# Layer-0 seven-product up projection and its token-operand generator reworked, with a weight-stream limit, one-ahead loads for the row modulation, and retuned side-work rates

A Trainium2 kernel in Tile, reviewed for correctness before it was run.

## The reference

~~~python
import jax, jax.numpy as jnp
from jax import lax
import numpy as np
D_MODEL = 1024
BATCH = 1
SEQ = 512
DEPTH = 2
GRID_W = 64
CTX_LEN = 256
N_MOD = 6
EPS = 1e-6
D_CONV = 512
CONV_K = 31
ATT_HEADS = 8
ATT_KV_HEADS = 2
ATT_HD = 64
ATT_GROUPS = ATT_HEADS // ATT_KV_HEADS
ROPE_THETA = 10000.0
Q_BLOCK = 128
RET_HEADS = 8
RET_DK = 64
RET_DV = 64
RET_CHUNK = 128
D_FF = 2816
FFN_K = 3
N_BRANCH = 3
IN_SIZES = (2 * D_CONV, ATT_HEADS * ATT_HD, ATT_KV_HEADS * ATT_HD, ATT_KV_HEADS * ATT_HD,
            RET_HEADS * RET_DK, RET_HEADS * RET_DK, RET_HEADS * RET_DV, RET_HEADS * RET_DV,
            N_BRANCH * D_MODEL)
IN_COLS = sum(IN_SIZES)
IN_SPLITS = tuple(sum(IN_SIZES[:i + 1]) for i in range(len(IN_SIZES) - 1))
kernel_name = "hybrid_conv_gqa_retention_dit_block"
def rms_norm(x, g):
    xf = x.astype(jnp.float32)
    y = xf * lax.rsqrt(jnp.mean(xf * xf, axis=-1, keepdims=True) + EPS)
    return (y * g.astype(jnp.float32)).astype(x.dtype)
def layer_norm(x, g, b):
    xf = x.astype(jnp.float32)
    mu = jnp.mean(xf, axis=-1, keepdims=True)
    xc = xf - mu
    y = xc * lax.rsqrt(jnp.mean(xc * xc, axis=-1, keepdims=True) + EPS)
    return (y * g.astype(jnp.float32) + b.astype(jnp.float32)).astype(x.dtype)
def modulate(h, shift, scale):
    return h * (1.0 + scale) + shift
def heads(t, n):
    return t.reshape(t.shape[:-1] + (n, t.shape[-1] // n))
def dwconv(x, w, b):
    k = w.shape[0]
    pad = k // 2
    y = lax.conv_general_dilated(x, w[:, None, :].astype(x.dtype), (1,), [(pad, pad)],
                                 dimension_numbers=('NWC', 'WIO', 'NWC'),
                                 feature_group_count=x.shape[-1])
    return y + b.astype(x.dtype)
def axial_rope_tables(seq_len):
    rows = seq_len // GRID_W
    row = jnp.repeat(jnp.arange(rows, dtype=jnp.float32), GRID_W)
    col = jnp.tile(jnp.arange(GRID_W, dtype=jnp.float32), rows)
    n_freq = ATT_HD // 4
    inv = ROPE_THETA ** (-jnp.arange(n_freq, dtype=jnp.float32) / n_freq)
    ang_r = row[:, None] * inv[None, :]
    ang_c = col[:, None] * inv[None, :]
    return (jnp.cos(ang_r), jnp.sin(ang_r), jnp.cos(ang_c), jnp.sin(ang_c))
def _rotate(x, cos, sin):
    half = x.shape[-1] // 2
    x1, x2 = x[..., :half], x[..., half:]
    cs, sn = cos[None, :, None, :], sin[None, :, None, :]
    return jnp.concatenate([x1 * cs - x2 * sn, x2 * cs + x1 * sn], axis=-1)
def apply_axial_rope(x, tabs):
    cos_r, sin_r, cos_c, sin_c = tabs
    half = ATT_HD // 2
    xf = x.astype(jnp.float32)
    out = jnp.concatenate([_rotate(xf[..., :half], cos_r, sin_r),
                           _rotate(xf[..., half:], cos_c, sin_c)], axis=-1)
    return out.astype(x.dtype)
def gqa_attend(q, k, v):
    b, lq = q.shape[:2]
    qg = q.reshape(b, lq, ATT_KV_HEADS, ATT_GROUPS, ATT_HD)
    s = jnp.einsum('bqkgd,bskd->bkgqs', qg, k).astype(jnp.float32) * (ATT_HD ** -0.5)
    p = jax.nn.softmax(s, axis=-1).astype(v.dtype)
    o = jnp.einsum('bkgqs,bskd->bqkgd', p, v)
    return o.reshape(b, lq, ATT_HEADS * ATT_HD)
def latent_attention(q, k_lat, v_lat, k_ctx, v_ctx):
    b, l = q.shape[:2]
    k_all = jnp.concatenate([k_ctx, k_lat], axis=1)
    v_all = jnp.concatenate([v_ctx, v_lat], axis=1)
    nb = l // Q_BLOCK
    qb = q.reshape(b, nb, Q_BLOCK, ATT_HEADS, ATT_HD).swapaxes(0, 1)
    o = lax.map(lambda qi: gqa_attend(qi, k_all, v_all), qb)
    return o.swapaxes(0, 1).reshape(b, l, ATT_HEADS * ATT_HD)
def retention_scan(q, k, v, log_gamma, s0):
    dt = v.dtype
    q, k, v = q.astype(jnp.float32), k.astype(jnp.float32), v.astype(jnp.float32)
    log_gamma = log_gamma.astype(jnp.float32)
    b, l, h, _ = q.shape
    dv = v.shape[-1]
    n = l // RET_CHUNK
    def to_chunks(a):
        return a.reshape(b, n, RET_CHUNK, h, a.shape[-1]).transpose(1, 0, 2, 3, 4)
    idx = jnp.arange(RET_CHUNK, dtype=jnp.float32)
    rel = idx[:, None] - idx[None, :]
    lower = rel >= 0
    decay_in = jnp.where(lower[None], jnp.exp(jnp.where(lower, rel, 0.0)[None] * log_gamma[:, None, None]), 0.0)
    q_dec = jnp.exp((idx + 1.0)[:, None] * log_gamma[None, :])
    k_dec = jnp.exp((RET_CHUNK - 1.0 - idx)[:, None] * log_gamma[None, :])
    chunk_dec = jnp.exp(RET_CHUNK * log_gamma)
    def step(state, inp):
        qc, kc, vc = inp
        inner = jnp.einsum('bihd,bjhd->bhij', qc, kc) * decay_in
        o = (jnp.einsum('bhij,bjhe->bihe', inner, vc)
             + jnp.einsum('bihd,bhde->bihe', qc * q_dec[:, :, None], state))
        state = state * chunk_dec[:, None, None] + jnp.einsum('bjhd,bjhe->bhde', kc * k_dec[:, :, None], vc)
        return state, o
    state, o = lax.scan(step, s0.astype(jnp.float32), (to_chunks(q), to_chunks(k), to_chunks(v)))
    o = o.transpose(1, 0, 2, 3, 4).reshape(b, l, h, dv)
    return o.astype(dt), state
def bidir_retention(q, k, v, q_c, k_c, v_c, log_gamma):
    b = q.shape[0]
    s0 = jnp.zeros((b, RET_HEADS, RET_DK, RET_DV), jnp.float32)
    flip = lambda a: a[:, ::-1]
    o_cf, s_f = retention_scan(q_c, k_c, v_c, log_gamma[0], s0)
    o_cb, s_b = retention_scan(flip(q_c), flip(k_c), flip(v_c), log_gamma[1], s0)
    o_lf, _ = retention_scan(q, k, v, log_gamma[0], s_f)
    o_lb, _ = retention_scan(flip(q), flip(k), flip(v), log_gamma[1], s_b)
    return o_lf + flip(o_lb), o_cf + flip(o_cb)
def retention_output(o, gate, g):
    of = o.astype(jnp.float32)
    mu = jnp.mean(of, axis=-1, keepdims=True)
    oc = of - mu
    y = oc * lax.rsqrt(jnp.mean(oc * oc, axis=-1, keepdims=True) + EPS)
    y = y.reshape(o.shape[:2] + (RET_HEADS * RET_DV,)) * g.astype(jnp.float32)
    return y.astype(o.dtype) * jax.nn.silu(gate)
def conv_module(glu_in, dw_w, dw_b, ln_g, ln_b):
    a, bg = jnp.split(glu_in, 2, axis=-1)
    u = dwconv(a * jax.nn.sigmoid(bg), dw_w, dw_b)
    return jax.nn.silu(layer_norm(u, ln_g, ln_b))
def merge_branches(gates, a, att, ret, w_pa, w_pb, w_pc):
    ga, gb, gc = jnp.split(jax.nn.sigmoid(gates), N_BRANCH, axis=-1)
    return ga * (a @ w_pa) + gb * (att @ w_pb) + gc * (ret @ w_pc)
def conv_ffn(h, w_up, dw_w, dw_b, w_down):
    gt, val = jnp.split(h @ w_up, 2, axis=-1)
    gt = dwconv(gt, dw_w, dw_b)
    return (jax.nn.silu(gt) * val) @ w_down
def setup_inputs(seed: int = 0) -> dict:
    key = jax.random.key(seed)
    ks = jax.random.split(key, 32)
    f32 = jnp.float32
    nrm = lambda k, shape, s: jax.random.normal(k, shape, f32) * s
    base_logit = jnp.log(2.0 ** (5.0 + jnp.arange(RET_HEADS, dtype=f32)) - 1.0)
    return {
        "x": nrm(ks[0], (BATCH, SEQ, D_MODEL), 1.0),
        "c": nrm(ks[1], (BATCH, D_MODEL), 1.0),
        "ctx": nrm(ks[2], (BATCH, CTX_LEN, D_MODEL), 1.0),
        "c_ctx": nrm(ks[3], (D_MODEL,), 1.0),
        "w_ada": nrm(ks[4], (DEPTH, D_MODEL, N_MOD * D_MODEL), 0.5 * D_MODEL ** -0.5),
        "b_ada": nrm(ks[5], (DEPTH, N_MOD * D_MODEL), 0.02),
        "norm1_g": 1.0 + nrm(ks[6], (DEPTH, D_MODEL), 0.02),
        "w_in": nrm(ks[7], (DEPTH, D_MODEL, IN_COLS), D_MODEL ** -0.5),
        "b_in": nrm(ks[8], (DEPTH, IN_COLS), 0.02),
        "conv_dw_w": nrm(ks[9], (DEPTH, CONV_K, D_CONV), CONV_K ** -0.5),
        "conv_dw_b": nrm(ks[10], (DEPTH, D_CONV), 0.02),
        "conv_ln_g": 1.0 + nrm(ks[11], (DEPTH, D_CONV), 0.02),
        "conv_ln_b": nrm(ks[12], (DEPTH, D_CONV), 0.02),
        "q_norm_g": 1.0 + nrm(ks[13], (DEPTH, ATT_HD), 0.02),
        "k_norm_g": 1.0 + nrm(ks[14], (DEPTH, ATT_HD), 0.02),
        "ret_decay_logit": base_logit[None, None, :] + nrm(ks[15], (DEPTH, 2, RET_HEADS), 0.1),
        "ret_gn_g": 1.0 + nrm(ks[16], (DEPTH, RET_HEADS * RET_DV), 0.02),
        "w_pa": nrm(ks[17], (DEPTH, D_CONV, D_MODEL), D_CONV ** -0.5),
        "w_pb": nrm(ks[18], (DEPTH, ATT_HEADS * ATT_HD, D_MODEL), (ATT_HEADS * ATT_HD) ** -0.5),
        "w_pc": nrm(ks[19], (DEPTH, RET_HEADS * RET_DV, D_MODEL), (RET_HEADS * RET_DV) ** -0.5),
        "w_out": nrm(ks[20], (DEPTH, D_MODEL, D_MODEL), D_MODEL ** -0.5),
        "norm2_g": 1.0 + nrm(ks[21], (DEPTH, D_MODEL), 0.02),
        "w_up": nrm(ks[22], (DEPTH, D_MODEL, 2 * D_FF), D_MODEL ** -0.5),
        "ffn_dw_w": nrm(ks[23], (DEPTH, FFN_K, D_FF), FFN_K ** -0.5),
        "ffn_dw_b": nrm(ks[24], (DEPTH, D_FF), 0.02),
        "w_down": nrm(ks[25], (DEPTH, D_FF, D_MODEL), D_FF ** -0.5),
        "final_norm_g": 1.0 + nrm(ks[26], (D_MODEL,), 0.02),
    }
def reference(x, c, ctx, c_ctx, w_ada, b_ada, norm1_g, w_in, b_in, conv_dw_w, conv_dw_b,
              conv_ln_g, conv_ln_b, q_norm_g, k_norm_g, ret_decay_logit, ret_gn_g,
              w_pa, w_pb, w_pc, w_out, norm2_g, w_up, ffn_dw_w, ffn_dw_b, w_down, final_norm_g):
    seq_len = x.shape[1]
    rope = axial_rope_tables(seq_len)
    xc = ctx
    silu_c = jax.nn.silu(c)
    silu_cc = jax.nn.silu(c_ctx)
    for l in range(DEPTH):
        last = l == DEPTH - 1
        mod_l = (silu_c @ w_ada[l] + b_ada[l])[:, None, :]
        mod_c = silu_cc @ w_ada[l] + b_ada[l]
        sh1, sc1, g1, sh2, sc2, g2 = jnp.split(mod_l, N_MOD, axis=-1)
        csh1, csc1, cg1, csh2, csc2, cg2 = jnp.split(mod_c, N_MOD, axis=-1)
        h = modulate(rms_norm(x, norm1_g[l]), sh1, sc1)
        hc = modulate(rms_norm(xc, norm1_g[l]), csh1, csc1)
        glu, q, k, v, rq, rk, rv, rg, gates = jnp.split(h @ w_in[l] + b_in[l], IN_SPLITS, axis=-1)
        glu_c, q_c, k_c, v_c, rq_c, rk_c, rv_c, rg_c, gates_c = jnp.split(hc @ w_in[l] + b_in[l], IN_SPLITS, axis=-1)
        a = conv_module(glu, conv_dw_w[l], conv_dw_b[l], conv_ln_g[l], conv_ln_b[l])
        q = apply_axial_rope(rms_norm(heads(q, ATT_HEADS), q_norm_g[l]), rope)
        k = apply_axial_rope(rms_norm(heads(k, ATT_KV_HEADS), k_norm_g[l]), rope)
        v = heads(v, ATT_KV_HEADS)
        k_c = rms_norm(heads(k_c, ATT_KV_HEADS), k_norm_g[l])
        v_c = heads(v_c, ATT_KV_HEADS)
        att = latent_attention(q, k, v, k_c, v_c)
        log_gamma = jax.nn.log_sigmoid(ret_decay_logit[l].astype(jnp.float32))
        scale_k = RET_DK ** -0.5
        ret, ret_c = bidir_retention(heads(rq, RET_HEADS), heads(rk, RET_HEADS) * scale_k, heads(rv, RET_HEADS),
                                     heads(rq_c, RET_HEADS), heads(rk_c, RET_HEADS) * scale_k, heads(rv_c, RET_HEADS),
                                     log_gamma)
        ret = retention_output(ret, rg, ret_gn_g[l])
        y = merge_branches(gates, a, att, ret, w_pa[l], w_pb[l], w_pc[l]) @ w_out[l]
        x = x + g1 * y
        if not last:
            a_c = conv_module(glu_c, conv_dw_w[l], conv_dw_b[l], conv_ln_g[l], conv_ln_b[l])
            q_c = rms_norm(heads(q_c, ATT_HEADS), q_norm_g[l])
            att_c = gqa_attend(q_c, k_c, v_c)
            ret_c = retention_output(ret_c, rg_c, ret_gn_g[l])
            y_c = merge_branches(gates_c, a_c, att_c, ret_c, w_pa[l], w_pb[l], w_pc[l]) @ w_out[l]
            xc = xc + cg1 * y_c
        x = x + g2 * conv_ffn(modulate(rms_norm(x, norm2_g[l]), sh2, sc2),
                              w_up[l], ffn_dw_w[l], ffn_dw_b[l], w_down[l])
        if not last:
            xc = xc + cg2 * conv_ffn(modulate(rms_norm(xc, norm2_g[l]), csh2, csc2),
                                     w_up[l], ffn_dw_w[l], ffn_dw_b[l], w_down[l])
    return rms_norm(x, final_norm_g)
_drawn_inputs = setup_inputs
def setup_inputs(seed=0):
    import zlib
    import numpy as np
    out = dict(_drawn_inputs(seed))
    spreads = {}
    factors = {'norm1_g': 7.945,
     'b_in': 4.466,
     'conv_dw_b': 51.087,
     'conv_ln_g': 64.0,
     'conv_ln_b': 64.0,
     'q_norm_g': 8.0,
     'k_norm_g': 8.0,
     'ret_gn_g': 8.0,
     'norm2_g': 6.129,
     'ffn_dw_b': 8.0,
     'final_norm_g': 7.761}
    for name, (base, spread) in spreads.items():
        noise = np.random.default_rng([zlib.crc32(name.encode()), seed]).standard_normal(out[name].shape)
        drawn = base * np.exp(spread * noise) if base else spread * noise
        out[name] = __import__('jax').numpy.asarray(drawn.astype(out[name].dtype))
    for name, factor in factors.items():
        out[name] = (out[name] * factor).astype(out[name].dtype)
    return out
~~~

## The kernel before

This version passed the check below.

Parts that the change does not touch are left out, as marked.

~~~python
from contextlib import ExitStack, contextmanager
import numpy as np
import concourse.bass as bass
import concourse.tile as tile
from concourse import mybir
F32 = mybir.dt.float32
F32R = mybir.dt.float32r
AF = mybir.ActivationFunctionType
ALU = mybir.AluOpType
AX = mybir.AxisListType
PSUM = bass.MemoryType.PSUM
P = 128
D = 1024
KC = D // P
SEQ = 512
CTX = 256
TALL = SEQ + CTX
DEPTH = 2
EPS = 1e-6
CONV_K = 31
DFF = 2816
NFF = DFF // P
SUB = 1024
NUP = 74
NSUB = 140
START = ((0, 256, 2), (256, 256, 0), (512, 256, 4), (768, 256, 0))
ND = 4
RAWB, RAWS = 2, 6
WB = 4
NSLOT = 45
ORDER = ('K Q0 R0 Q1 A R1 G0 C G1 G2 G3 P0 P1 P2 P3 T T T T',
         'K Q0 Q1 R0 A G0 C R1 G1 G2 G3 P0 P1 P2 P3 T T T T T T')
ATT_LEAD, RET_LEAD = (3, 2), (1, 1)
ATTR, RETR, CONVR, ADAR = (1.0, 1.0), (1.4, 1.6), (0.4, 0.4), (0.06, 0.28, 0.4, 0.55)
QLAG = 2
HOLDO, HOLDD = (4, 4), (4, 6)
LEADO, LEADD, LEADB = 2, 2, ((0, 0, 0), (4, 0, 4))
FIRST = (1, 2)
RSPLIT = (2, 3)
EARLY = 6
FILL = 5
PEP, DVP, LATE = (4,), (2, 3), (5,)
NADA = 24 + 8 * len(PEP)
ROWS = 1552
V_BIN, V_N1, V_N2, V_CW, V_CB, V_LG, V_LB, V_GN, V_FW, V_FB, V_ADA, V_N = (
    0, 54, 62, 70, 194, 198, 202, 206, 210, 276, 298, 346)
R_Q, R_KV, R_RV, R_QG, R_QGP, R_KG, R_KGP, R_DEC = 0, 512, 768, 1280, 1344, 1408, 1472, 1536
C_ID, C_FOLD, C_BLK, C_MF, C_MB = 0, 128, 256, 384, 512
ALL = [(0, SEQ), (SEQ, CTX)]
LAT = [(0, SEQ)]
HALF = TALL // 2
EVEN = [(0, HALF), (HALF, HALF)]
Q = 4 * P
def even(segs):
    return EVEN if len(segs) > 1 else segs
def kinds(pts):
    for pt, o, c in pts:
        a = max(0, min(c, SEQ - o))
        if a:
            yield pt[:, :a], o, a
        if a < c:
            yield pt[:, a:c], o + a, c - a
def spans(segs):
    for o, c in segs:
        a = max(0, min(c, SEQ - o))
        yield from [(o, a)] * (a > 0) + [(o + a, c - a)] * (a < c)
UPFIRST = 2
CUTS = ((0, 4), (4, 8), (8, 12), (12, 16), (16, NFF))
CUTAT = {5: 0, 9: 1, 13: 2, 17: 3}
def up_order():
    first = range(UPFIRST)
    out = [(n, c) for c in first for n in ("11", "12")] + [(n, c) for n in ("S2", "S1", "S3") for c in first]
    for c in range(UPFIRST - 1):
        out += [("22", c), ("S4", c)]
    for c in range(UPFIRST, NFF):
        out += [("11", c), ("22", c - 1), ("S4", c - 1)]
        if c in CUTAT:
            out.append((CUTAT[c],))
        out += [("12", c), ("S2", c), ("S1", c), ("S3", c)]
    return out + [("22", NFF - 1), ("S4", NFF - 1)]
def up_blocks(c, row, half):
    return [(("w_up", 0, (4 * half + j) * P, row * DFF + c * P), P) for j in range(4)]
# ... lines 83 to 87 left out
class Stream:
    def __init__(self, k, dram):
        self.k, self.dram = k, dram
        self.items, self.units, self.need, self.blocks = [], [0], [], []
        self.ab, self.de = {}, {}
        def load():
            self.blocks.append([])
            return len(self.blocks) - 1
        def tiles(n):
            for _ in range(n):
                self.items.append(load())
                self.units.append(self.units[-1] + 2)
                self.need.append(len(self.blocks))
        tiles(NUP)
        for x in up_order():
            if len(x) == 1:
                a, b = CUTS[x[0]]
# ... lines 105 to 107 left out
            if name == "11":
                self.ab[c] = load()
                self.blocks[-1] = up_blocks(c, 0, 0) + up_blocks(c, 0, 1)
            elif name == "S2":
                self.de[c] = load()
                self.blocks[-1] = up_blocks(c, 1, 1) + up_blocks(c, 1, 0)
            self.items.append(x)
            self.units.append(self.units[-1] + 1)
            self.need.append(len(self.blocks))
        tiles(DEPTH * NSUB - len(self.blocks))
        self.limit = self.total = len(self.items)
        self.raw, self.s1 = {}, {}
        self.split = {}
# ... lines 121 to 126 left out
    def issue(self, upto):
        while self.issued < min(upto, self.need[self.limit - 1]):
            i = self.issued
            t = self.k.raw_pool.tile([P, SUB], F32, tag="raw", name=f"raw{i}")
# ... lines 131 to 154 left out
    def prepare(self, base):
        nc, pool = self.k.nc, self.k.wpool
        base = max(base, 0)
        while self.done < self.limit and self.units[self.done + 1] - self.units[base] <= 2 * WB:
# ... lines 159 to 161 left out
            if isinstance(x, tuple):
                r = self.operand(*x)
                t = pool.tile([P, SUB], F32R, tag=("whi", "wlo")[self.tag], name=f"wop{i}")
                self.tag = 1 - self.tag
                hi, lo = t[:, :Q], t[:, Q:]
            else:
                r = self.raw.pop(x)
                hi = pool.tile([P, SUB], F32R, tag="whi", name=f"whi{i}")
                lo = pool.tile([P, SUB], F32R, tag="wlo", name=f"wlo{i}")
# ... lines 171 to 180 left out
    def step(self, held=0):
# ... lines 182 to 184 left out
        self.prepare(min(self.cur - held, self.cur if self.kept is None else self.kept))
    def next(self, key, cols, held=0):
        if self.off + cols > SUB:
            self.step(held)
# ... lines 189 to 192 left out
        return hi[:, o:o + cols], lo[:, o:o + cols]
    def next_operand(self, *x):
        self.step()
        self.off = SUB
# ... lines 197 to 220 left out
class Kern:
    def __init__(self, ctx, tc, io):
# ... lines 223 to 226 left out
        self.cpool = ep(tc.tile_pool(name="consts", bufs=1))
        self.raw_pool = ep(tc.tile_pool(name="raw", bufs=RAWS))
        self.wpool = ep(tc.tile_pool(name="wsplit", bufs=WB))
        self.spool = ep(tc.tile_pool(name="slots", bufs=NSLOT))
        self.small = ep(tc.tile_pool(name="small", bufs=4))
        self.pp = ep(tc.tile_pool(name="ps", bufs=8 - ND, space=PSUM))
        self.pd = ep(tc.tile_pool(name="pd", bufs=ND, space=PSUM))
        self.dram = ep(tc.tile_pool(name="dram", bufs=1, space=bass.MemoryType.DRAM))
# ... lines 235 to 237 left out
    def S(self, name="s", dt=F32):
        return self.spool.tile([P, TALL], dt, tag="s", name=self.nm(name))
    def ps(self):
        return self.pp.tile([P, 512], F32, tag="ps", name=self.nm("ps"))
    def dps(self):
        return self.pd.tile([P, 512], F32, tag="pd", name=self.nm("pd"))
    def sm(self, cols, tag):
        return self.small.tile([P, cols], F32, tag=tag, name=self.nm(tag))
    def mm(self, out, w, x, start, stop):
        return self.nc.tensor.matmul(out, w, x, start=start, stop=stop)
    @contextmanager
# ... lines 249 to 254 left out
    def in_order(self):
# ... lines 256 to 261 left out
        for i in traced[n:]:
            if i.engine in last:
                if last[i.engine]:
                    self.tc.add_manual_dep(i, last[i.engine], info, reason="order")
# ... lines 266 to 274 left out
    def finish(self, *ss):
        for s in ss:
            s.finish()
        self.sides = [s for s in self.sides if s.alive]
    def blocks(self, key, n):
        return [self.W.next(key(k), P) for k in range(n)]
    def chunk(self, pts, w, x, k, n):
        (wh, wl), (xh, xl) = w, x
        for i, (w, x) in enumerate(((wh, xh), (wh, xl), (wl, xh))):
            for pt, o, c in pts:
                self.mm(pt, w, x[:, o:o + c], k == 0 and i == 0, k == n - 1 and i == 2)
    def dense(self, key, xs, segs, ws=None, bank=None):
        pts = [((bank or self.dps)()[:, :c], o, c) for o, c in segs]
        n = len(xs)
        for k in range(n):
            self.chunk(pts, ws[k] if ws else self.W.next(key(k), P), xs[k], k, n)
        self.cost = n * 3 * sum(c for _, c in segs) * 0.000425
        return pts
    def last_chunks(self, key, xs, segs, hold, evac, norm, lead=0):
        n = len(xs)
        if lead:
            for m, pts in enumerate(self.group([lambda k, m=m: key(m, k) for m in range(lead)], xs, segs)):
                evac(m, pts)
            self.tick(self.cost)
        for m in range(lead, KC - hold):
            evac(m, self.dense(lambda k: key(m, k), xs, segs))
            self.tick(self.cost)
        self.W.keep(P)
        ws, tiles = [], []
        for m in range(KC - hold, KC):
            ws.append([])
            for k in range(n):
                ws[-1].append(self.W.next(key(m, k), P))
                if k == 0:
                    tiles.append(self.W.cur)
        tiles.append(self.W.cur + (self.W.off == SUB))
        gen = None
        halves = parts(segs)
        for i, hs in enumerate(halves):
            for j, m in enumerate(range(KC - hold, KC)):
                evac(m, self.dense(None, xs, hs, ws[j]))
                if i == len(halves) - 1:
                    ws[j] = None
                    self.W.release(tiles[j + 1])
                if gen:
                    for _ in range(1 + KC // hold):
                        next(gen, None)
                self.tick(self.cost)
            if gen:
                for _ in gen:
                    pass
            gen = norm(hs)
        self.W.release()
        return gen
    def pair(self, banks, ws, xs, segs, mid=None):
        n = len(xs)
        for k in range(n):
            if k == FILL and mid:
                next(mid, None)
            for pts, w in zip(banks, ws):
                part = [(pt[:, a - o:a - o + b], a, b) for pt, o, c in pts for a, b in segs if o <= a < o + c]
                self.chunk(part, w[k], xs[k], k, n)
        self.cost = len(ws) * n * 3 * sum(c for _, c in segs) * 0.000425
    def group(self, keys, xs, segs):
        self.W.keep(P)
        ws = [self.blocks(key, len(xs)) for key in keys]
        banks = [[(self.dps()[:, :c], o, c) for o, c in segs] for _ in keys]
        self.pair(banks, ws, xs, segs)
        self.W.release()
        return banks
    def win(self, m, segs):
        l = self.l
        return self.dense(lambda k: ("w_in", l, k * P, m * P), self.h, even(segs))
    def split(self, t, width, name):
        nc = self.nc
        hi, lo = self.S(name + "h", F32R), self.S(name + "l", F32R)
        nc.scalar.activation(hi[:, :width], t[:, :width], AF.Copy)
        nc.vector.tensor_tensor(lo[:, :width], t[:, :width], hi[:, :width].bitcast(F32), op=ALU.subtract)
        return hi, lo
    def setup(self):
        nc, io, cp = self.nc, self.io, self.cpool
        self.cst = cp.tile([P, 640], F32, name="cst")
# ... lines 357 to 359 left out
        cv = cp.tile([P, KC, 2], F32, name="cv")
        nc.gpsimd.dma_start(cv, io["cvec"])
        nc.gpsimd.dma_start(self.cst, io["cst"])
        self.fg = cp.tile([P, KC], F32, name="fg")
        self.vecs, self.hbin, self.hln, self.mod, self.coef = [], [], [], [], []
        for l in range(DEPTH):
            v = cp.tile([P, V_N], F32, name=f"vec{l}")
# ... lines 367 to 369 left out
            self.mod.append(cp.tile([P, 48, 2], F32, name=f"mod{l}"))
            self.coef.append(cp.tile([P, 3 * KC, 2], F32, name=f"coef{l}"))
        self.ones = cp.tile([P, P], F32, name="ones")
        nc.vector.memset(self.ones, 1.0 / D)
        self.ones5 = cp.tile([P, P], F32, name="ones5")
        nc.vector.memset(self.ones5, 1.0 / 512)
        self.eps = cp.tile([P, 1], F32, name="eps")
        nc.vector.memset(self.eps, EPS)
        th = cp.tile([P, KC, 2], F32, name="cth")
        nc.scalar.activation(th, cv, AF.Tanh, scale=0.5)
        nc.vector.tensor_scalar(th, th, 0.5, 0.5, op0=ALU.mult, op1=ALU.add)
        self.cc = cp.tile([P, KC, 32], F32, name="cc")
        nc.vector.memset(self.cc, 0.0)
        nc.vector.tensor_tensor(self.cc[:, :, 0:2], th, cv, op=ALU.mult)
    def setup2(self):
# ... lines 385 to 391 left out
        for l in range(DEPTH):
            hb = cp.tile([P, 54], F32, name=f"hbin{l}")
            nc.vector.tensor_scalar(hb, self.vecs[l][:, V_BIN:V_BIN + 54], 0.5, None, op0=ALU.mult)
            self.hbin.append(hb)
            hl = cp.tile([P, 8], F32, name=f"hln{l}")
            nc.vector.tensor_scalar(hl, self.vecs[l][:, V_LG:V_LG + 8], 0.5, None, op0=ALU.mult)
            self.hln.append(hl)
    def ada_load(self, l, pc, c0, w, slots=False):
        size, end = (TALL if slots else SUB), KC * w
        for a in range(0, end, size):
# ... lines 402 to 405 left out
            else:
                raw = self.raw_pool.tile([P, SUB], F32, tag="raw", name=f"rawa{i}")
            self.nc.sync.dma_start(raw[:, :b - a], self.io["wada"][i][:, :b - a])
            self.ada_blocks.append((l, pc * D + c0, w, a, b))
            yield raw, a, b
    def ada_part(self, l, pc, c0, w, raws=None):
        nc = self.nc
        v, mod = self.vecs[l], self.mod[l]
        pt = self.ps()
        for raw, a, b in raws or self.ada_load(l, pc, c0, w):
            o = a
            while o < b:
                kc, c = divmod(o, w)
                q, m = kc % 4, min(w - c, b - o)
                self.mm(pt[32 * q:32 * q + 32, c:c + m], self.cc[:, kc, :], raw[:, o - a:o - a + m], kc < 4, kc >= 4)
                o += m
            yield 2.0 * (b - a) / (KC * w)
        yield 0.0
        n = w // P
        b0 = 8 * pc + c0 // P
        tr, g = self.S("adat"), self.sm(32, "adag")[:, :w // 16]
        nc.vector.transpose(tr[:, :w], pt[:, :w])
# ... lines 428 to 430 left out
        pf = self.ps()[:, :w // 16]
        self.mm(pf, self.fold, g, True, True)
        fv = pf.rearrange("p (b q j) -> p b q j", q=4, j=2)
        m = mod[:, b0:b0 + n, :]
        for q in range(4):
            r = slice(32 * q, 32 * q + 32)
            bias = v[r, V_ADA + b0:V_ADA + b0 + n].rearrange("p (c o) -> p c o", o=1)
            nc.vector.tensor_tensor(m[r], fv[r, :, q, :], bias.to_broadcast([32, n, 2]), op=ALU.add)
        self.coefs(l, pc, c0 // P, n, 2)
        yield 0.7
    def coefs(self, l, pc, a, n, nv):
        nc = self.nc
        v, cf = self.vecs[l], self.coef[l]
        m = self.mod[l][:, 8 * pc + a:8 * pc + a + n, :nv]
        if pc in (1, 4):
            o, vo = (0, V_N1) if pc == 1 else (KC, V_N2)
            gv = v[:, vo + a:vo + a + n].rearrange("p (c o) -> p c o", o=1)
            d = cf[:, o + a:o + a + n, :nv]
            nc.vector.tensor_scalar(d, m, 1.0, -0.5, op0=ALU.add, op1=ALU.mult)
            nc.vector.tensor_tensor(d, d, gv.to_broadcast([P, n, nv]), op=ALU.mult)
        elif pc == 2:
            nc.vector.tensor_scalar(cf[:, 2 * KC + a:2 * KC + a + n, :nv], m, 0.5, None, op0=ALU.mult)
    def ada(self, l, pieces):
        for pc in pieces:
            for c0 in (0, 512):
                yield from self.ada_part(l, pc, c0, 512)
    def ada_rows(self, l, pieces):
        nc = self.nc
        v = self.vecs[l]
        if self.crow is None:
            self.crow = [self.S("crow") for _ in range(3)]
            for t, o, w in zip(self.crow, (0, TALL, 2 * TALL), (TALL, TALL, 512)):
                nc.gpsimd.dma_start(t[:, :w], self.io["crow"][:, o:o + w])
                th = self.S("crowt")
                nc.scalar.activation(th[:, :w], t[:, :w], AF.Tanh, scale=0.5)
                nc.vector.tensor_scalar(th[:, :w], th[:, :w], 0.5, 0.5, op0=ALU.mult, op1=ALU.add)
                nc.vector.tensor_tensor(t[:, :w], t[:, :w], th[:, :w], op=ALU.mult)
                yield 1.8
        rows, rest = self.crow, D - TALL
        row = [((rows[0], 0, 0, TALL), (rows[2], 0, TALL, D)), ((rows[1], 0, 0, TALL), (rows[2], rest, TALL, D))]
        for pc in pieces:
            nv = 2 if pc < 2 or l + 1 < DEPTH else 1
            acc = self.sm(32, "adag").rearrange("p (c j h) -> p c j h", j=2, h=2)
            for c in range(KC):
                raw = self.raw_pool.tile([P, SUB], F32, tag="raw", name=f"rowa{l}_{pc}_{c}")
                nc.gpsimd.dma_start(raw, self.io["wadt"][l, 8 * pc + c])
                for j in range(nv):
                    for h, (t, o, a, b) in enumerate(row[j]):
                        out = raw[:, a:b] if j == nv - 1 else self.S("junk")[:, :b - a]
                        nc.vector.scalar_tensor_tensor(out, raw[:, a:b], 1.0, t[:, o:o + b - a], op0=ALU.mult,
                                                       op1=ALU.mult, accum_out=acc[:, c, j, h:h + 1])
                    yield 1.3
            m = self.mod[l][:, 8 * pc:8 * pc + 8, :nv]
            bias = v[:, V_ADA + 8 * pc:V_ADA + 8 * pc + 8].rearrange("p (c o) -> p c o", o=1)
            nc.vector.tensor_tensor(m, acc[:, :, :nv, 0], acc[:, :, :nv, 1], op=ALU.add)
            nc.vector.tensor_tensor(m, m, bias.to_broadcast([P, KC, nv]), op=ALU.add)
            self.coefs(l, pc, 0, KC, nv)
            yield 0.5
    def ada_late(self, l, parts):
# ... lines 490 to 493 left out
    def rstd2(self, pts, name, y=None):
        nc = self.nc
        y, t = y or self.S(name), self.S(name + "t")
        for pt, o, c in pts:
            nc.scalar.activation(y[:, o:o + c], pt, AF.Abs_reciprocal_sqrt, bias=self.eps[:, 0:1])
# ... lines 499 to 503 left out
        return y
    def sq_add(self, m, x, segs, last=False):
        nc = self.nc
        s = slice(segs[0][0], segs[-1][0] + segs[-1][1])
# ... lines 508 to 517 left out
    def sq_rstd(self, segs, y):
        pts = []
        for o, c in segs:
            pt = self.ps()
            sqs = [self.sq] if self.sq2 is None else [self.sq, self.sq2]
            for i, t in enumerate(sqs):
                self.mm(pt[:, :c], self.ones, t[:, o:o + c], i == 0, i == len(sqs) - 1)
            pts.append((pt[:, :c], o, c))
        self.sq2 = None
        return self.rstd2(pts, "rstd", y)
    def norm(self, l, which, xs, out):
        r = self.S("rstd")
        def gen(segs):
# ... lines 531 to 541 left out
    def split_tokens(self, l, xs, ops):
        nc = self.nc
        r = self.S("rstd")
        raw = {}
        def block(name, i, half, k0, segs):
            cf, sh = self.coef[l], self.mod[l]
            t = raw[name, i] = self.S("b")
            for e in range(2):
                k = k0 + 2 * i + e
# ... lines 551 to 557 left out
        def gen(segs):
            half = segs[0][0]
            self.sq_rstd(segs, r)
            yield
            if not half:
                for name, k0 in (("11", 0), ("12", 4)):
                    for i in range(2):
                        block(name, i, half, k0, segs)
                        yield
                        parts(name, raw[name, i], i)
                        yield
                return
            t3, t2 = [None, None], [None, None]
            for i in range(2):
                for name, k0 in (("u", 0), ("v", 4)):
                    block(name, i, half, k0, segs)
                    yield
                u, v, b = raw["u", i], raw["v", i], raw["11", i]
                t3[i], t2[i] = self.S("t3"), self.S("t2")
                nc.vector.tensor_tensor(t3[i], v, u, op=ALU.subtract)
                nc.vector.scalar_tensor_tensor(t2[i], t3[i], -1.0, b, op0=ALU.mult, op1=ALU.subtract)
                yield
                parts("S2", t2[i], i)
                yield
            for i in range(2):
                u, b = raw["u", i], raw["11", i]
                nc.vector.tensor_tensor(u, b, u, op=ALU.subtract)
                parts("S1", u, i)
                yield
            for i in range(2):
                parts("S3", t3[i], i)
                yield
            for i in range(2):
                b = raw["12", i]
                nc.vector.scalar_tensor_tensor(t2[i], t2[i], -1.0, b, op0=ALU.mult, op1=ALU.subtract)
                parts("22", t2[i], i)
                yield
            for i in range(2):
                parts("S4", raw["v", i], i)
                yield
            raw.clear()
        return gen
    def modulated1(self, l, x, r, which, k, segs):
        cf = self.coef[l][:, which * KC + k, :]
        t = self.S("ht")
        for o, c in segs:
            s, j = slice(o, o + c), o // SEQ
            self.nc.vector.scalar_tensor_tensor(t[:, s], x[:, s], cf[:, j:j + 1], r[:, s], op0=ALU.mult, op1=ALU.mult)
        return t
# ... lines 607 to 631 left out
    def conv_gen(self, us, segs):
# ... lines 633 to 636 left out
        for c in range(4):
            while us[c] is None:
                yield None
            u, acc = us[c], self.S("cacc")
            w = lambda k: v[:, V_CW + c * CONV_K + k:V_CW + c * CONV_K + k + 1]
            nc.vector.tensor_scalar(acc[:, :width], u[:, :width], w(15), v[:, V_CB + c:V_CB + c + 1],
                                    op0=ALU.mult, op1=ALU.add)
# ... lines 644 to 697 left out
    def row_vectors(self, l):
        nc, io = self.nc, self.io
        self.rows = self.cpool.tile([P, ROWS - R_QG], F32, tag="rows", name=self.nm("rows"))
# ... lines 701 to 756 left out
    def pe_order(self, *after):
# ... lines 758 to 762 left out
        for i in traced[n:]:
            if i.engine != mybir.EngineType.PE:
                continue
            if last:
                self.tc.add_manual_dep(i, last, info(mybir.DependencyClass.NoSync), reason="order")
            else:
                for a in after:
                    self.tc.add_manual_dep(i, a.ins.name, info(mybir.DependencyClass.Sync), reason="together")
            last = i.name
    def ret_gen(self, p, rk, rq, sg, ctxq):
# ... lines 773 to 810 left out
        F, B = self.S("stf"), self.S("stb")
# ... lines 812 to 1004 left out
    def rope_tables(self, q):
# ... lines 1006 to 1011 left out
        for g, gp in ((R_QG, R_QGP), (R_KG, R_KGP)):
            t = self.S("cs")
            C = t[:, 0:256].rearrange("p (t d) -> p t d", t=4)
# ... lines 1015 to 1020 left out
        self.tabs = tabs
    def qk_post(self, raw, nh, t0, nt, tab, dst, scale=None, rs=None):
        nc = self.nc
        C, Sn, g = tab
# ... lines 1025 to 1089 left out
    def q_unit(self, u, nt, prods=None):
# ... lines 1091 to 1110 left out
        return gen()
    def att_gen(self, nt, ready):
        nc = self.nc
        out = {}
# ... lines 1115 to 1268 left out
    def run(self):
# ... lines 1270 to 1274 left out
        self.att_sp = [self.dram.tile([P, TALL], F32, name=f"attsp{i}") for i in range(4)]
        xsp = self.dram.tile([KC, P, SEQ], F32, name="xspill")
        xup = [self.dram.tile([P, TALL], F32, name=f"xup{k}") for k in range(KC)]
        first = self.start()
        xs = []
        for l in range(DEPTH):
# ... lines 1281 to 1283 left out
            T = SEQ if last else TALL
# ... lines 1285 to 1304 left out
    def layer_mixers(self, l, last, segs, T, xs, xsp, first, h2):
# ... lines 1306 to 1309 left out
        self.qrs = self.small.tile([P, 48], F32, tag="qrs", name=self.nm("qrs"), bufs=1)
# ... lines 1311 to 1319 left out
        def mixers():
            def ready(hp):
                if hp == 0:
                    self.finish(qk["K"], qk["Q0"])
# ... lines 1324 to 1341 left out
        for step in ORDER[l].split():
            kind, i = step[0], int(step[1:] or 0)
            if kind == "K":
                qk[step] = self.side(self.kv_unit(first.pop(0) if first else None))
            elif kind == "Q":
                qk[step] = self.side(self.q_unit(i, nt, first.pop(0) if first else None))
            elif kind == "R":
                self.rv_unit(i)
            elif kind == "A":
                mix = self.side(mixers())
            elif kind == "G":
                us[i] = self.glu(i, segs, T)
            elif kind == "C":
                conv = self.side(self.conv_gen(us, segs), CONVR[l])
            elif kind == "P":
                while self.att_done < min(4, i + ATT_LEAD[l]) or self.ret_done < i - RET_LEAD[l]:
                    mix.step()
                self.ret_in[i] = self.ret_inputs(i, segs, T)
            elif kind == "T":
                ths.append(self.gate(2, len(ths), segs))
        self.finish(mix)
        if l == 0:
            self.finish(ada)
            ada = self.side(self.ada_late(l, [DVP + LATE]), ADAR[1])
        else:
            ada = self.side(self.ada_late(l, [(2, 3, 4)]), ADAR[2])
        self.branch(2, "w_pc", self.ret_out, segs, merged, ths)
        del ths
        self.branch(1, "w_pb", self.reload(self.att_sp, 4, T), segs, merged)
        self.finish(conv)
        mm = []
        def load():
            if last:
                self.load_x(xs, lambda k: xsp[k], SEQ)
            else:
                self.load_x(xs, lambda k: io["xt"][k], TALL)
        def early():
            self.h = None
            mm.extend(self.split(m, T, "mg") for m in merged[:EARLY])
        self.branch(0, "w_pa", self.conv_out, segs, merged, (), load, early)
        if ada:
            self.finish(ada)
        mm.extend(self.split(m, T, "mg") for m in merged[EARLY:])
        merged.clear()
        g1 = self.coef[l][:, 2 * KC:3 * KC, :]
        def evac(m, pts):
            for pt, o, c in kinds(pts):
                s, j = slice(o, o + c), o // SEQ
                nc.vector.scalar_tensor_tensor(xs[m][:, s], pt, g1[:, m, j:j + 1], xs[m][:, s],
                                               op0=ALU.mult, op1=ALU.add)
            self.sq_add(m, xs[m], [(o, c) for _, o, c in pts], m == KC - 1)
        norm = self.norm(l, 1, xs, h2) if last else self.split_tokens(l, xs, h2)
        return self.last_chunks(lambda m, k: ("w_out", l, k * P, m * P), mm, even(segs), HOLDO[l], evac, norm, LEADO)
    def ffn(self, l, h2, xs, segs, T, gen, xsp, xup):
        nc = self.nc
        v = self.vecs[l]
        ada = Side(self.ada_late(l, [(), (1, 0)]) if l == 0 else self.ada_late(l, [LATE]), ADAR[3])
        cuts = [(0, 6), (6, 12), (12, 17), (17, 22)] if l else CUTS
        after = {8: [0], 14: [1], 22: [2]}
        hid = {}
        g2 = self.mod[l][:, 40:48, :]
        def up_g(c, pg):
            y = self.S("fy")
            w = lambda k: v[:, V_FW + 3 * c + k:V_FW + 3 * c + k + 1]
            for pt, o, n in pg:
                nc.scalar.activation(y[:, o:o + n], pt, AF.Identity, scale=w(1), bias=v[:, V_FB + c:V_FB + c + 1])
# ... lines 1408 to 1415 left out
        def up_v(c, y, pv):
# ... lines 1417 to 1419 left out
            self.tick(self.cost)
        keys = lambda c: [lambda k, b=b: ("w_up", l, k * P, b + c * P) for b in (0, DFF)]
        def up_first(n):
            self.W.keep(P)
            ws = [self.blocks(key, KC) for c in range(n) for key in keys(c)]
            banks = [[(self.dps()[:, :c], o, c) for o, c in segs] for _ in ws]
            a, b = parts(segs)
            self.pair(banks, ws, h2, a, gen)
            for _ in gen:
                pass
            if n == 1:
                self.pair(banks, ws, h2, b)
            else:
                tile = self.W.kept
                for i, w in enumerate(ws):
                    self.pair(banks[i:i + 1], [w], h2, b)
                    ws[i] = w = None
                    self.W.release(tile + i + 1)
            self.W.release()
            for c in range(n):
                up_v(c, up_g(c, banks[2 * c]), banks[2 * c + 1])
        def up(c):
            kg, kv = keys(c)
            y = up_g(c, self.dense(kg, h2, segs))
            up_v(c, y, self.dense(kv, h2, segs))
        def up_seven():
            X, Z, g, val = {}, {}, {}, {}
            def product(pt, name, c, start=True):
                wh, wl = self.W.next_operand(name, c)
                for k in range(4):
                    xh, xl = (a[:, k % 2 * HALF:(k % 2 + 1) * HALF] for a in h2[name][k // 2])
                    b = slice(k * P, k * P + P)
                    for i, (w, x) in enumerate(((wh, xh), (wh, xl), (wl, xh))):
                        nc.tensor.matmul(pt, w[:, b], x, start=start and k == 0 and i == 0, stop=k == 3 and i == 2,
                                         skip_group_check=not start)
            one, two = slice(0, HALF), slice(HALF, TALL)
            def p11(c):
                X[c], g[c], val[c] = self.dps()[:, :HALF], self.S("fg"), self.S("fv")
                product(X[c], "11", c)
                nc.scalar.activation(g[c][:, one], X[c], AF.Copy)
            def p12(c):
                pt = self.ps()[:, :HALF]
                product(pt, "12", c)
                nc.vector.tensor_tensor(g[c][:, one], g[c][:, one], pt, op=ALU.add)
            def s2(c):
                product(X[c], "S2", c, False)
                nc.scalar.activation(g[c][:, two], X[c], AF.Copy)
            def s1(c):
                Z[c] = (self.ps() if 0 < c < UPFIRST else self.dps())[:, :HALF]
                product(Z[c], "S1", c)
            def s3(c):
                product(X[c], "S3", c, False)
                nc.scalar.activation(val[c][:, two], X[c], AF.Copy, scale=-1.0)
                nc.vector.tensor_tensor(val[c][:, two], val[c][:, two], Z[c], op=ALU.subtract)
            def p22(c):
                product(X[c], "22", c, False)
                nc.scalar.activation(val[c][:, one], X.pop(c), AF.Copy, scale=-1.0)
            def s4(c):
                product(Z[c], "S4", c, False)
                gc = g.pop(c)
                nc.vector.tensor_tensor(gc[:, two], gc[:, two], Z.pop(c), op=ALU.add)
                y = self.S("fy")
                w = lambda k: v[:, V_FW + 3 * c + k:V_FW + 3 * c + k + 1]
                nc.scalar.activation(y, gc, AF.Identity, scale=w(1), bias=v[:, V_FB + c:V_FB + c + 1])
                for o, n in ALL:
                    nc.vector.scalar_tensor_tensor(y[:, o + 1:o + n], gc[:, o:o + n - 1], w(0), y[:, o + 1:o + n],
                                                   op0=ALU.mult, op1=ALU.add)
                    nc.vector.scalar_tensor_tensor(y[:, o:o + n - 1], gc[:, o + 1:o + n], w(2), y[:, o:o + n - 1],
                                                   op0=ALU.mult, op1=ALU.add)
                nc.scalar.activation(y, y, AF.Silu)
                vc = val.pop(c)
                nc.vector.tensor_tensor(vc, vc, y, op=ALU.mult)
                hid[c] = self.split(vc, T, "hid")
            steps = {"11": p11, "12": p12, "S2": s2, "S1": s1, "S3": s3, "22": p22, "S4": s4}
            n, started = 0, False
            for x in up_order():
                if len(x) == 1:
                    down(x[0])
                    continue
                if x[0] == "S2" and not started:
                    started = True
                    for _ in gen:
                        pass
                    xs.clear()
                steps[x[0]](x[1])
                n += 1
                if n == 1:
                    next(gen)
        def down(p):
            for m in range(KC):
                t = self.S("dx")
                pts = self.dense(lambda k: key(p)(m, k), [hid[c] for c in range(*cuts[p])], EVEN, None, self.ps)
                for pt, o, c in kinds(pts):
                    nc.scalar.activation(t[:, o:o + c], pt, AF.Copy, scale=g2[:, m, o // SEQ:o // SEQ + 1])
                nc.gpsimd.dma_start(xup[m], t, accum_op=ALU.add)
                ada.feed(self.cost)
            for i in range(*cuts[p]):
                del hid[i]
        def evac(m, pts):
            for pt, o, c in pts:
                s, j = slice(o, o + c), o // SEQ
                nc.vector.scalar_tensor_tensor(xs[m][:, s], pt, g2[:, m, j:j + 1], xs[m][:, s],
                                               op0=ALU.mult, op1=ALU.add)
        def evac_last(m, pts):
            evac(m, pts)
            self.sq_add(m, xs[m], [(o, c) for _, o, c in pts], m == KC - 1)
            if l + 1 == DEPTH:
                for _, o, c in pts:
                    s = slice(o, o + c)
                    nc.scalar.activation(xs[m][:, s], xs[m][:, s], AF.Copy, scale=self.fg[:, m:m + 1])
        def key(p):
            return lambda m, k: ("w_down", l, (cuts[p][0] + k) * P, m * P)
        if l == 0:
            for k in range(KC):
                nc.sync.dma_start(xup[k], xs[k])
            up_seven()
            ada.finish()
            h2.clear()
            for k in range(KC):
                xs.append(self.S("x"))
                nc.gpsimd.dma_start(xs[k], xup[k])
            self.row_vectors(l + 1)
        else:
            up_first(FIRST[l])
        for c in range(FIRST[l], NFF if l else 0):
            up(c)
            ada.feed(self.cost)
            if c == 8:
                ada.finish()
            for p in after.get(c + 1, []):
                for m in range(KC):
                    evac(m, self.dense(lambda k: key(p)(m, k), [hid[c] for c in range(*cuts[p])], segs))
                    self.tick(self.cost)
                for i in range(*cuts[p]):
                    del hid[i]
        h2.clear()
        self.h = []
        norm = self.out_norm(xs) if l + 1 == DEPTH else self.norm(l + 1, 0, xs, self.h)
        gen = self.last_chunks(key(-1), [hid[c] for c in range(*cuts[-1])], segs, HOLDD[l], evac_last, norm, 0 if l else LEADD)
        hid.clear()
        if l + 1 == DEPTH:
            for _ in gen:
                pass
            return None, None
        self.l = l + 1
# ... lines 1565 to 1567 left out
        for _ in gen:
            pass
        prods += self.tm_chunks(wb, range(4, 6))
        del wb
        self.W.release()
        for k in range(KC):
            nc.gpsimd.dma_start(xsp[k], xs[k][:, :SEQ])
        return [], [prods]
class _Off:
    def __init__(self, t, off):
        self.t, self.off = t, off
    def __getitem__(self, key):
        p, c = key
        return self.t[p, c.start - self.off:c.stop - self.off]
class _Rv:
    def __init__(self, slots, t):
        self.slots, self.t = slots, t
    def __getitem__(self, key):
        p, c = key
        u, o = divmod(c.start, 256)
        i = u * 6 + self.t
        s, b = divmod(i, 3)
        return self.slots[s][p, b * 256 + o:b * 256 + o + c.stop - c.start]
def _blocks(tiles, arrs):
    out = np.empty((len(tiles), P, SUB), np.float32)
    for t, blocks in zip(out, tiles):
        off = 0
# ... lines 1595 to 1620 left out
def kernel(**inputs):
# ... lines 1622 to 1657 left out
    for k, s in shapes.items():
        io[k] = nc.dram_tensor(k, s, F32, kind="ExternalInput").ap()
    io["out"] = nc.dram_tensor("out_t", (KC, P, SEQ), F32, kind="ExternalOutput").ap()
# ... lines 1661 to 1673 left out
~~~

## The change

The change keeps the tensor engine busier where layer 0 passes from the output projection into the seven-product feed-forward. Three column blocks now open the phase, so six products can run before the second token half is normalised. The token generator then hands over its operands stage by stage, and the first S2 products are interleaved by halves of the contraction. The weight stream is held at the last early operand until S2 is reached. The row-wise modulation work loads one tile ahead and is paced more slowly.

~~~diff
--- before.py
+++ after.py
@@ -30,9 +30,9 @@
 NSLOT = 45
 ORDER = ('K Q0 R0 Q1 A R1 G0 C G1 G2 G3 P0 P1 P2 P3 T T T T',
          'K Q0 Q1 R0 A G0 C R1 G1 G2 G3 P0 P1 P2 P3 T T T T T T')
 ATT_LEAD, RET_LEAD = (3, 2), (1, 1)
-ATTR, RETR, CONVR, ADAR = (1.0, 1.0), (1.4, 1.6), (0.4, 0.4), (0.06, 0.28, 0.4, 0.55)
+ATTR, RETR, CONVR, ADAR = (1.0, 1.0), (1.4, 1.6), (0.4, 0.4), (0.06, 0.28, 0.4, 0.33)
 QLAG = 2
 HOLDO, HOLDD = (4, 4), (4, 6)
 LEADO, LEADD, LEADB = 2, 2, ((0, 0, 0), (4, 0, 4))
 FIRST = (1, 2)
@@ -63,9 +63,9 @@
 def spans(segs):
     for o, c in segs:
         a = max(0, min(c, SEQ - o))
         yield from [(o, a)] * (a > 0) + [(o + a, c - a)] * (a < c)
-UPFIRST = 2
+UPFIRST = 3
 CUTS = ((0, 4), (4, 8), (8, 12), (12, 16), (16, NFF))
 CUTAT = {5: 0, 9: 1, 13: 2, 17: 3}
 def up_order():
     first = range(UPFIRST)
@@ -289,9 +289,9 @@
         for k in range(n):
             self.chunk(pts, ws[k] if ws else self.W.next(key(k), P), xs[k], k, n)
         self.cost = n * 3 * sum(c for _, c in segs) * 0.000425
         return pts
-    def last_chunks(self, key, xs, segs, hold, evac, norm, lead=0):
+    def last_chunks(self, key, xs, segs, hold, evac, norm, lead=0, limit=None):
         n = len(xs)
         if lead:
             for m, pts in enumerate(self.group([lambda k, m=m: key(m, k) for m in range(lead)], xs, segs)):
                 evac(m, pts)
@@ -299,8 +299,10 @@
         for m in range(lead, KC - hold):
             evac(m, self.dense(lambda k: key(m, k), xs, segs))
             self.tick(self.cost)
         self.W.keep(P)
+        if limit:
+            self.W.limit = limit
         ws, tiles = [], []
         for m in range(KC - hold, KC):
             ws.append([])
             for k in range(n):
@@ -467,14 +469,21 @@
                 nc.vector.tensor_tensor(t[:, :w], t[:, :w], th[:, :w], op=ALU.mult)
                 yield 1.8
         rows, rest = self.crow, D - TALL
         row = [((rows[0], 0, 0, TALL), (rows[2], 0, TALL, D)), ((rows[1], 0, 0, TALL), (rows[2], rest, TALL, D))]
-        for pc in pieces:
+        loaded = []
+        def load(i):
+            if i < KC * len(pieces):
+                pc, c = pieces[i // KC], i % KC
+                loaded.append(self.raw_pool.tile([P, SUB], F32, tag="raw", name=f"rowa{l}_{pc}_{c}"))
+                nc.gpsimd.dma_start(loaded[-1], self.io["wadt"][l, 8 * pc + c])
+        load(0)
+        for n, pc in enumerate(pieces):
             nv = 2 if pc < 2 or l + 1 < DEPTH else 1
             acc = self.sm(32, "adag").rearrange("p (c j h) -> p c j h", j=2, h=2)
             for c in range(KC):
-                raw = self.raw_pool.tile([P, SUB], F32, tag="raw", name=f"rowa{l}_{pc}_{c}")
-                nc.gpsimd.dma_start(raw, self.io["wadt"][l, 8 * pc + c])
+                raw = loaded.pop(0)
+                load(KC * n + c + 1)
                 for j in range(nv):
                     for h, (t, o, a, b) in enumerate(row[j]):
                         out = raw[:, a:b] if j == nv - 1 else self.S("junk")[:, :b - a]
                         nc.vector.scalar_tensor_tensor(out, raw[:, a:b], 1.0, t[:, o:o + b - a], op0=ALU.mult,
@@ -570,32 +579,30 @@
             t3, t2 = [None, None], [None, None]
             for i in range(2):
                 for name, k0 in (("u", 0), ("v", 4)):
                     block(name, i, half, k0, segs)
-                    yield
                 u, v, b = raw["u", i], raw["v", i], raw["11", i]
                 t3[i], t2[i] = self.S("t3"), self.S("t2")
                 nc.vector.tensor_tensor(t3[i], v, u, op=ALU.subtract)
                 nc.vector.scalar_tensor_tensor(t2[i], t3[i], -1.0, b, op0=ALU.mult, op1=ALU.subtract)
-                yield
                 parts("S2", t2[i], i)
-                yield
+            yield "S2"
             for i in range(2):
                 u, b = raw["u", i], raw["11", i]
                 nc.vector.tensor_tensor(u, b, u, op=ALU.subtract)
                 parts("S1", u, i)
-                yield
+            yield "S1"
             for i in range(2):
                 parts("S3", t3[i], i)
-                yield
+            yield "S3"
             for i in range(2):
                 b = raw["12", i]
                 nc.vector.scalar_tensor_tensor(t2[i], t2[i], -1.0, b, op0=ALU.mult, op1=ALU.subtract)
                 parts("22", t2[i], i)
-                yield
+            yield "22"
             for i in range(2):
                 parts("S4", raw["v", i], i)
-                yield
+            yield "S4"
             raw.clear()
         return gen
     def modulated1(self, l, x, r, which, k, segs):
         cf = self.coef[l][:, which * KC + k, :]
@@ -1390,9 +1397,10 @@
                 nc.vector.scalar_tensor_tensor(xs[m][:, s], pt, g1[:, m, j:j + 1], xs[m][:, s],
                                                op0=ALU.mult, op1=ALU.add)
             self.sq_add(m, xs[m], [(o, c) for _, o, c in pts], m == KC - 1)
         norm = self.norm(l, 1, xs, h2) if last else self.split_tokens(l, xs, h2)
-        return self.last_chunks(lambda m, k: ("w_out", l, k * P, m * P), mm, even(segs), HOLDO[l], evac, norm, LEADO)
+        return self.last_chunks(lambda m, k: ("w_out", l, k * P, m * P), mm, even(segs), HOLDO[l], evac, norm, LEADO,
+                                None if l else NUP + 2 * UPFIRST)
     def ffn(self, l, h2, xs, segs, T, gen, xsp, xup):
         nc = self.nc
         v = self.vecs[l]
         ada = Side(self.ada_late(l, [(), (1, 0)]) if l == 0 else self.ada_late(l, [LATE]), ADAR[3])
@@ -1443,11 +1451,11 @@
             y = up_g(c, self.dense(kg, h2, segs))
             up_v(c, y, self.dense(kv, h2, segs))
         def up_seven():
             X, Z, g, val = {}, {}, {}, {}
-            def product(pt, name, c, start=True):
-                wh, wl = self.W.next_operand(name, c)
-                for k in range(4):
+            def product(pt, name, c, start=True, ws=None, ks=range(4)):
+                wh, wl = ws or self.W.next_operand(name, c)
+                for k in ks:
                     xh, xl = (a[:, k % 2 * HALF:(k % 2 + 1) * HALF] for a in h2[name][k // 2])
                     b = slice(k * P, k * P + P)
                     for i, (w, x) in enumerate(((wh, xh), (wh, xl), (wl, xh))):
                         nc.tensor.matmul(pt, w[:, b], x, start=start and k == 0 and i == 0, stop=k == 3 and i == 2,
@@ -1460,8 +1468,15 @@
             def p12(c):
                 pt = self.ps()[:, :HALF]
                 product(pt, "12", c)
                 nc.vector.tensor_tensor(g[c][:, one], g[c][:, one], pt, op=ALU.add)
+            def s2_first():
+                ws = [self.W.next_operand("S2", c) for c in range(UPFIRST)]
+                for ks in ((0, 1), (2, 3)):
+                    for c in range(UPFIRST):
+                        product(X[c], "S2", c, False, ws[c], ks)
+                for c in range(UPFIRST):
+                    nc.scalar.activation(g[c][:, two], X[c], AF.Copy)
             def s2(c):
                 product(X[c], "S2", c, False)
                 nc.scalar.activation(g[c][:, two], X[c], AF.Copy)
             def s1(c):
@@ -1490,22 +1505,23 @@
                 vc = val.pop(c)
                 nc.vector.tensor_tensor(vc, vc, y, op=ALU.mult)
                 hid[c] = self.split(vc, T, "hid")
             steps = {"11": p11, "12": p12, "S2": s2, "S1": s1, "S3": s3, "22": p22, "S4": s4}
-            n, started = 0, False
-            for x in up_order():
+            ready = {"11", "12"}
+            for n, x in enumerate(up_order()):
                 if len(x) == 1:
                     down(x[0])
                     continue
-                if x[0] == "S2" and not started:
-                    started = True
-                    for _ in gen:
-                        pass
-                    xs.clear()
-                steps[x[0]](x[1])
-                n += 1
-                if n == 1:
+                while x[0] not in ready:
+                    ready.add(next(gen))
+                if x == ("S2", 0):
+                    self.W.limit = self.W.total
+                    s2_first()
+                elif x[0] != "S2" or x[1] >= UPFIRST:
+                    steps[x[0]](x[1])
+                if n == 0:
                     next(gen)
+            xs.clear()
         def down(p):
             for m in range(KC):
                 t = self.S("dx")
                 pts = self.dense(lambda k: key(p)(m, k), [hid[c] for c in range(*cuts[p])], EVEN, None, self.ps)
@@ -1543,9 +1559,9 @@
             up_first(FIRST[l])
         for c in range(FIRST[l], NFF if l else 0):
             up(c)
             ada.feed(self.cost)
-            if c == 8:
+            if c == 6:
                 ada.finish()
             for p in after.get(c + 1, []):
                 for m in range(KC):
                     evac(m, self.dense(lambda k: key(p)(m, k), [hid[c] for c in range(*cuts[p])], segs))
~~~

## The check

The check is the build for the chip, then a run in the instruction-level simulator with its race detector on. The run must end, and the outputs must be finite and agree with the reference within bounds. The ways it can end:

A. it passes
B. a data race: two accesses to the same memory (SBUF, PSUM or DRAM) that nothing orders, a PSUM bank conflict among them
C. a semaphore race: a wait that different increments can meet, or an increment or clear that is not ordered with a wait and can change what the wait sees
D. deadlock or hang: instructions wait on each other for ever, whether the build finds the cycle, the simulator stops, or the run times out
E. NaN or inf turns up in an output or on the way
F. wrong values: finite, but they differ from the reference by more than the check allows
G. a read of memory that was never written or still holds another tile's data, or an access out of bounds
H. the build refuses the kernel: no space, an operand or instruction that the hardware rules do not allow, or a check of the builder such as low-precision accumulation
I. the chip stops the program with an error

## The review, before the run

**Generator protocol.** `if n == 0: next(gen)` consumes the bare `yield` after `sq_rstd`. The loop `while x[0] not in ready: ready.add(next(gen))` then meets "S2", "S1", "S3", "22", "S4". That is the order in which `up_order()` first names them, so there is no StopIteration and no `h2[name]` is read before it is built. The first-half generator still yields None and is drained in `last_chunks`. All reads of `xs` fall inside the "S2" stage.

**Unfinished generator and late `xs.clear()`.** `raw.clear()` is never reached, and `xs` keeps its references until the loop ends. If Python lifetime freed slots, eight `x` tiles beside 28 operand slots and the other live tiles would overflow 45. The old code already exceeded that by lifetime at its last stage: 28 + 8 `xs` + 8 `raw` + 4 `t2`/`t3` + `rstd` + 2 `g` = 51, and it passed. Release therefore follows accessors. Counted that way, the opening phase stays near 40.

**Steady slots.** At `S4` of c=20: 28 operands, 3 `crow`, 8 `hid`, then `g`, `val` and the split reach about 43. The last block reaches 44. Slower ada keeps `crow` longer, but this still fits 45.

**PSUM.**
- `pd` has 4 banks: X0, X1, X2 and Z0 fill it exactly. X3 is written after "22" and "S4" of blocks 0 and 1, so banks are free by then.
- `ps` has 4 banks: Z1 and Z2 hold two. `p12` and `sq_rstd` are transient, and `down` starts only at c=5.

**Accumulation.** In `s2_first`, each X[c] has its own bank. No S2 matmul sets start, and stop is only at k==3. The Trainium skill's PSUM page says a matmul without the first flag adds where the bit is set. `p11` set those bits, and its ACT copy out is ordered before the S2 writes by the bank dependency.

**Weight window (least trusted).** `ws = [self.W.next_operand("S2", c) for c in range(UPFIRST)]` steps three times with `held=0`.
- The first step prepares items 80–87, which is 4 `whi` + 4 `wlo`.
- The second and third steps trace items 88 and 89 before items 80 and 81 are read, so each tag holds five tiles in code order against four slots.
- Items 88 and 89 must wait for the S2 products. Those need only items 80–82, the "S2" token operands and X0–X2, all traced earlier. The wait has no cycle, so it costs a stall.

**Raw pool.** Three blocks need ab0–ab2 and de0–de2 together, exactly `RAWS = 6`. A lookahead load of ab3 waits for the last use of block 0, which does not depend on ab3. The previous ada is finished before `w_out`, and the ffn ada is first fed in `down(0)`. It therefore holds no raw tile here unless `Side` starts its generator early, which is not shown. Temporaries inside `operand` are also not shown.

**Ada prefetch.** `load(KC * n + c + 1)` is bounded by `KC * len(pieces)`, and each tile is popped once, in order. A pause can hold two raw tiles. The stream then needs about three (ab and de of one block, ab of the next), which fits in six.

**Limit.** `NUP + 2 * UPFIRST` = 80 ends just after ("12", 2). `W.limit = W.total` is set before the S2 step. The held `w_out` tiles lie below 74.

**Layer 1.** At rate 0.33, five feeds may not finish the modulation. `if c == 6: ada.finish()` precedes the first evacuation using `g2`, at c=7.

**Host packing.** The weight block order comes from `up_order()` in `Stream`. Assuming the host packer uses those blocks, it follows the new count. Product algebra and precision are unchanged.

Chances: A 0.75, B 0.02, C 0.01, D 0.13, E 0.01, F 0.03, G 0.02, H 0.02, I 0.01.

Forecast: A

## The result

The version passed the check. It also gave the right result on a Trainium2 chip.

## An earlier try

An earlier version of this change read memory that it had not written, or went out of bounds:

~~~text
RuntimeError: Attempt to read data for sbuf tensor mod1_88 (id: 13) accessed memory that's uninitialized
~~~

From that version to this one:

~~~diff
--- before.py
+++ after.py
@@ -1554,19 +1554,19 @@
             for k in range(KC):
                 xs.append(self.S("x"))
                 nc.gpsimd.dma_start(xs[k], xup[k])
             self.row_vectors(l + 1)
         else:
             up_first(FIRST[l])
         for c in range(FIRST[l], NFF if l else 0):
             up(c)
             ada.feed(self.cost)
-            if c == 8:
+            if c == 6:
                 ada.finish()
             for p in after.get(c + 1, []):
                 for m in range(KC):
                     evac(m, self.dense(lambda k: key(p)(m, k), [hid[c] for c in range(*cuts[p])], segs))
                     self.tick(self.cost)
                 for i in range(*cuts[p]):
                     del hid[i]
         h2.clear()
         self.h = []
~~~

## Which parts matter

Each of these was run through the same check:

- the change without its part at lines 475 to 581 (from `raw = self.raw_pool.tile([P, SUB], F32, tag="raw", name=f"rowa{l}_{pc}`) of the kernel before: was refused by the build ("StopIteration:  /   line 1681, in kernel: k.run() /   line 1300, in run: xs, first = self.ffn(l, h2, xs, segs, T, gen, xsp, xup)")

## Why

**Late modulation in layer 1.** This place is decided by a run. `g2 = self.mod[l][:, 40:48, :]` is piece 5, and in layer 1 only `ada_late(l, [LATE])` writes it. The key 8 in `after = {8: [0], 14: [1], 22: [2]}` is met at c=7, so the first `evac` that reads `g2` is traced in that trip.

The loop starts at `FIRST[1]` = 2 and feeds after each `up(c)`. By the time of that read there have been six feeds, at c=2 to 7. Each has cost 8 · 3 · 512 · 0.000425 ≈ 5.22.

- At the old rate of 0.55, six feeds give about 17.2.
- At 0.33 they give about 10.3.
- The generator reaches the write of `mod` only after eight yields of 1.3, which is 10.4, plus 5.4 more if the `crow` tiles must be loaded first.

The old rate covers either sum and the new one covers neither. `Side.feed` is left out above, so this arithmetic assumes that a feed credits cost times rate.

The earlier try had the rate 0.33 with `if c == 8: ada.finish()`, one trip after the read. It failed with `sbuf tensor mod1_88 (id: 13) accessed memory that's uninitialized`. The only difference to the final version is `if c == 6:`. That line traces the rest of the generator before c=7, whatever the rate, so there is a write for the read to depend on. Layer 0 shares the rate but calls `ada.finish()` straight after `up_seven()`.

**Generator and consumer.** `while x[0] not in ready: ready.add(next(gen))` needs the generator to yield stage names. With the part up to line 581, which holds `yield "S2"`, left out, the build stopped with StopIteration: the bare yields in its place add only `None`, so "S2" is never found and the generator runs out. The later named yields lie after that line. In the final version the yields "S2", "S1", "S3", "22", "S4" come in the order in which `up_order()` first names them, and each comes after its `parts(...)` calls. That run also left out the one-ahead load in `ada_rows`, so it says nothing about the load alone.

**Stream window.** Items 74–79 are the six "11"/"12" operands, so `NUP + 2 * UPFIRST` = 80 ends the limit exactly before ("S2", 0). `self.W.limit = self.W.total` precedes `s2_first()`. If the lines left out step as the review assumes, items 88 and 89 are prepared before the matmuls on items 80 and 81 are traced. The waiter, item 88, then comes earlier in code than the reads that release its slot. Those matmuls need items 80–82, the "S2" tokens and X0–X2, none of which depends on item 88. The wait can therefore end, and the passing build agrees.

**PSUM.** X0, X1, X2 and Z0 fill the four `pd` banks; `0 < c < UPFIRST` sends Z1 and Z2 to `ps`. X3 follows the last reads of X0 and X1. The interleaved S2 halves use `start=False` in separate banks, so they add to the sums that `p11` began. The Trainium skill's PSUM page says that a matmul with the first flag clears the whole bank's bits in its quadrants. A start at the first S2 matmul would therefore have dropped the "11" sum (not run).

**Not settled.** The slot count against 45, the raw-pool count, the exact value of the limit and the prefetch depth were not varied. They are known only to be sufficient together.

## On a chip

The result states that this version also gave the right values on a Trainium2 chip, so little is left open for this input. A simulator pass alone leaves open what the chip does with reads that the simulator refuses: the Trainium skill's PSUM page says data and bits persist across kernels in one process, and nothing shown says what the earlier try's SBUF read of `mod1` would have returned there (not run).

## The review in hindsight

The forecast of A was right. The step that the earlier try confirms is "five feeds may not finish the modulation. `if c == 6: ada.finish()` precedes the first evacuation using `g2`, at c=7." It ties a slower rate to the reader that a forced finish must precede, and the earlier try failed at exactly that pair. The StopIteration of the run without `yield "S2"` confirms that the consumer needs the stage names; it does not test their order.

The real flaw is one of weight. The review names the weight window as least trusted and gives deadlock 0.13, while the modulation gets two lines near the end without a sum of its costs. The costs stood in the code: about 1.72 per feed against yields of 1.3 per tile. If a feed credits cost times rate, they would have shown that the rate alone no longer finishes in time and that the moved line is what keeps the read safe.

The slot argument, "Release therefore follows accessors", was inferred from the old version passing; the new pass agrees with it but does not isolate it.

## What to carry to other kernels

When background work is traced a little at a time, slowing its rate moves its last write later in the code. Find the first reader of its result and check that a forced finish stands before that reader, not merely near it. When a consumer starts to depend on what a generator yields, change both together and compare the order of the yields with the order of the requests. A read traced before its write has no writer to wait for, so automatic ordering does not save it.
